# A change to a kernel

A Trainium2 kernel in Tile. Each change is traced through the code before it is run; then its result is given, and at the end why.

## The inputs

From the reference program:

~~~python
D_MODEL = 1024
BATCH = 1
SEQ = 512
DEPTH = 2
DEC_BATCH = 8
DEC_SEQ = 1
PAST_LEN = 4096
PAGE_SIZE = 128
N_META = 16
HEAD_DIM = 64
D_R = D_MODEL
N_HEADS = D_R // HEAD_DIM
D_C = D_MODEL
CONV_W = 3
LORA_W = 64
LORA_A = 64
LORA_G = 128
D_SHIFT = 3 * D_R + LORA_W + LORA_A + LORA_G
D_PROJ = D_SHIFT + 3 * D_C + 2 * D_MODEL
D_FF = 2816
RMS_EPS = 1e-6
GN_EPS = 64e-5
kernel_name = 'rwkv7_shortconv_macaron_hybrid_step'
_drawn_inputs = setup_inputs
def setup_inputs(seed: int = 0) -> dict:
    key = jax.random.key(seed)
    ks = jax.random.split(key, 28)
    def nrm(k, shape, s):
        return jax.random.normal(k, shape, jnp.float32) * s
    return {
        'x_prompt': nrm(ks[0], (BATCH, SEQ, D_MODEL), 1.0),
        'x_sample': nrm(ks[1], (DEC_BATCH, DEC_SEQ, D_MODEL), 1.0),
        'state_wkv': nrm(ks[2], (DEPTH, DEC_BATCH, N_HEADS, HEAD_DIM, HEAD_DIM), 0.3),
        'state_shift': nrm(ks[3], (DEPTH, DEC_BATCH, D_SHIFT), 1.0),
        'state_conv': nrm(ks[4], (DEPTH, DEC_BATCH, CONV_W - 1, D_C), 1.0),
        'meta_tokens': nrm(ks[5], (N_META, D_MODEL), 1.0),
        'norm_ffn1': 1.0 + nrm(ks[6], (DEPTH, D_MODEL), 0.02),
        'ffn1_w_in': nrm(ks[7], (DEPTH, D_MODEL, 2 * D_FF), D_MODEL ** -0.5),
        'ffn1_w_out': nrm(ks[8], (DEPTH, D_FF, D_MODEL), D_FF ** -0.5),
        'norm_mix': 1.0 + nrm(ks[9], (DEPTH, D_MODEL), 0.02),
        'w_in': nrm(ks[10], (DEPTH, D_MODEL, D_PROJ), D_MODEL ** -0.5),
        'mu_shift': jax.random.uniform(ks[11], (DEPTH, D_SHIFT), jnp.float32),
        'w0': jax.random.uniform(ks[12], (DEPTH, D_R), jnp.float32, minval=-4.0, maxval=1.0),
        'w_w2': nrm(ks[13], (DEPTH, LORA_W, D_R), 0.1 * LORA_W ** -0.5),
        'a0': nrm(ks[14], (DEPTH, D_R), 0.1),
        'w_a2': nrm(ks[15], (DEPTH, LORA_A, D_R), 0.5 * LORA_A ** -0.5),
        'w_g2': nrm(ks[16], (DEPTH, LORA_G, D_R), LORA_G ** -0.5),
        'k_k': 0.85 + nrm(ks[17], (DEPTH, D_R), 0.02),
        'k_a': 1.0 + nrm(ks[18], (DEPTH, D_R), 0.02),
        'r_k': nrm(ks[19], (DEPTH, N_HEADS, HEAD_DIM), 0.1),
        'lnx_w': 1.0 + nrm(ks[20], (DEPTH, D_R), 0.02),
        'lnx_b': nrm(ks[21], (DEPTH, D_R), 0.02),
        'conv_w': nrm(ks[22], (DEPTH, CONV_W, D_C), CONV_W ** -0.5),
        'w_o': nrm(ks[23], (DEPTH, D_MODEL, D_MODEL), D_MODEL ** -0.5),
        'norm_ffn2': 1.0 + nrm(ks[24], (DEPTH, D_MODEL), 0.02),
        'ffn2_w_in': nrm(ks[25], (DEPTH, D_MODEL, 2 * D_FF), D_MODEL ** -0.5),
        'ffn2_w_out': nrm(ks[26], (DEPTH, D_FF, D_MODEL), D_FF ** -0.5),
        'norm_final': 1.0 + nrm(ks[27], (D_MODEL,), 0.02),
    }
def setup_inputs(seed=0):
    import zlib
    import numpy as np
    out = dict(_drawn_inputs(seed))
    spreads = {}
    factors = {'norm_ffn1': 3.418,
     'w_w2': 6.672,
     'k_k': 84.484,
     'lnx_w': 27.487,
     'lnx_b': 27.08,
     'norm_ffn2': 5.359,
     'norm_final': 30.072,
     'r_k': 4.176}
    for name, (base, spread) in spreads.items():
        noise = np.random.default_rng([zlib.crc32(name.encode()), seed]).standard_normal(out[name].shape)
        drawn = base * np.exp(spread * noise) if base else spread * noise
        out[name] = __import__('jax').numpy.asarray(drawn.astype(out[name].dtype))
    for name, factor in factors.items():
        out[name] = (out[name] * factor).astype(out[name].dtype)
    return out
~~~

## The kernel

This version passes the check below. Parts that the changes do not touch are left out, as marked.

~~~python
from contextlib import ExitStack
import concourse.bass as bass
import concourse.tile as tile
from concourse import mybir
F32 = mybir.dt.float32
F32R = mybir.dt.float32r
AF = mybir.ActivationFunctionType
ALU = mybir.AluOpType
AX = mybir.AxisListType
PSUM = bass.MemoryType.PSUM
DRAM = bass.MemoryType.DRAM
P = 128
DEPTH = 2
NMETA = 16
SEQ = 512
L = NMETA + SEQ
NB = 8
NT = L + NB
H2 = NT // 2
KD = 8
FFT = 22
GROUPS = [(0, 8), (8, 8), (16, 6)]
C = 48
NC = L // C
D = 64
QW = 2 * C + D
MW = QW + 2 * C
NMV = 3
RW = C + D
NH = 16
INV_V = ()
FSCHED = [1, 1, 1, 1, 0, 1, 1, 1, 1]
RMS_EPS = 1e-6
GN_EPS = 64e-5
CDEC = 0.6065306597126334
_PC = {}
_o = 0
for _n, _w in (("g1", 8), ("gm", 8), ("g2", 8), ("mu", 26), ("w0", 8), ("a0", 8), ("kk", 8), ("ka", 8),
               ("rk", 8), ("lnw", 8), ("lnb", 8), ("cw", 24)):
    _PC[_n] = (_o, _w)
    _o += _w
NPAR = _o
def v2(ap):
    return ap.rearrange("p (a b) -> p a b", a=2)
def c3(ap):
    return ap.rearrange("p (c t) -> p c t", c=NC)
class Build:
    def __init__(self, ctx, tc, io):
        self.ctx, self.tc, self.nc, self.io = ctx, tc, tc.nc, io
    def consts(self):
        nc, tc = self.nc, self.tc
        cp = self.cp = self.ctx.enter_context(tc.tile_pool(name="cp", bufs=1))
        self.wp = self.ctx.enter_context(tc.tile_pool(name="wp", bufs=2))
        self.dp = self.ctx.enter_context(tc.tile_pool(name="dp", bufs=1, space=DRAM))
        cc = self.io["consts"]
        self.cst = {}
        off = 0
        for n, w in CONSTS:
            t = cp.tile([P, w], F32, name="c_" + n)
            nc.sync.dma_start(out=t, in_=cc[:, off:off + w])
            self.cst[n] = t
            off += w
        self.par = []
        for l in range(DEPTH):
            t = cp.tile([P, NPAR], F32, name=f"par{l}")
            nc.sync.dma_start(out=t, in_=self.io["params"][l])
            self.par.append(t)
        self.gfin = cp.tile([P, KD], F32, name="gfin")
        nc.sync.dma_start(out=self.gfin, in_=self.io["gfin"])
        self.bias = {}
        for n, v in (("eps", RMS_EPS), ("neps", -0.5 * RMS_EPS), ("gneps", GN_EPS)):
            t = cp.tile([P, 1], F32, name="b_" + n)
            nc.vector.memset(t, v)
            self.bias[n] = t
        self.R = cp.tile([P, NT], F32, name="R")
        self.XD = self.dp.tile([P, KD, NT], F32, name="XD")
    def pcol(self, l, n, i):
        o, w = _PC[n]
        return self.par[l][:, o + i:o + i + 1]
    def load_split(self, src, n, lo_eng=None):
        nc, wp = self.nc, self.wp
        rt = wp.tile([P, 1024], F32, tag="raw", name="raw")
        raw = rt[:, :n]
        nc.sync.dma_start(out=raw, in_=src)
        hi = wp.tile([P, 1024], F32R, tag="hi", name="hi")
        nc.scalar.activation(out=hi[:, :n], in_=raw, func=AF.Copy)
        lo = wp.tile([P, 1024], F32R, tag="lo", name="lo")
        (lo_eng or nc.vector).tensor_tensor(out=lo[:, :n], in0=raw, in1=hi[:, :n].bitcast(F32), op=ALU.subtract)
        return hi, lo
    def mm3(self, acc, hi, lo, ah, al, nk, c0=0):
        nc = self.nc
        for k in range(nk):
            w = slice((c0 + k) * P, (c0 + k + 1) * P)
            for i, (a, b) in enumerate(((hi, ah), (hi, al), (lo, ah))):
                for s in range(2):
                    nc.tensor.matmul(out=acc[:, s, :H2], lhsT=a[:, w], rhs=b[:, k, s * H2:(s + 1) * H2],
                                     start=(k == 0 and i == 0), stop=(k == nk - 1 and i == 2))
    def rms_rstd(self, pool, psp, X, out):
        nc = self.nc
        acc = None
        for k in range(KD):
            sq = pool.tile([P, NT], F32, tag="t1", name="sq")
            nc.scalar.activation(out=sq, in_=X[:, k, :], func=AF.Square)
            if acc is None:
                acc = sq
            else:
                a2 = pool.tile([P, NT], F32, tag="q", name="sqa")
                nc.gpsimd.tensor_tensor(out=a2, in0=acc, in1=sq, op=ALU.add)
                acc = a2
        ss = psp.tile([P, 2, 512], F32, tag="ps", name="ss")
        for s in range(2):
            nc.tensor.matmul(out=ss[:, s, :H2], lhsT=self.cst["ones"], rhs=acc[:, s * H2:(s + 1) * H2],
                             start=True, stop=True)
        rt = pool.tile([P, NT], F32, tag="sg", name="rt")
        nc.scalar.activation(out=v2(rt), in_=ss[:, :, :H2], func=AF.Sqrt, scale=1.0 / 1024, bias=self.bias["eps"])
        mh = pool.tile([P, NT], F32, tag="q2", name="mh")
        nc.scalar.activation(out=v2(mh), in_=ss[:, :, :H2], func=AF.Identity, scale=-0.5 / 1024,
                             bias=self.bias["neps"])
        r0 = pool.tile([P, NT], F32, tag="h", name="r0")
        nc.vector.reciprocal(out=r0, in_=rt)
        ra = pool.tile([P, NT], F32, tag="sg", name="ra")
        nc.vector.tensor_tensor(out=ra, in0=r0, in1=r0, op=ALU.mult)
        rb = pool.tile([P, NT], F32, tag="q2", name="rb")
        nc.vector.tensor_tensor(out=rb, in0=ra, in1=mh, op=ALU.mult)
        nc.vector.scalar_tensor_tensor(out=out, in0=rb, scalar=1.5, in1=r0, op0=ALU.add, op1=ALU.mult)
    def prep(self, pool, psp, X, l, gname):
        nc = self.nc
        xh = self.act.tile([P, KD, NT], F32R, tag="xh", name="xh")
        xl = self.act.tile([P, KD, NT], F32R, tag="xl", name="xl")
        for k in range(KD):
            g = self.pcol(l, gname, k)
            nc.scalar.activation(out=xh[:, k, :], in_=X[:, k, :], func=AF.Copy, scale=g)
            nc.vector.scalar_tensor_tensor(out=xl[:, k, :], in0=X[:, k, :], scalar=g, in1=xh[:, k, :].bitcast(F32),
                                           op0=ALU.mult, op1=ALU.subtract)
        self.rms_rstd(pool, psp, X, self.R)
        return xh, xl
    def ffn(self, sp, psp, X, w1, w2, l, gname):
        nc = self.nc
        xh, xl = self.prep(sp, psp, X, l, gname)
        R = self.R
        hs = {}
        def ffin(gi):
            f0, nf = GROUPS[gi]
            hh = sp.tile([P, 8, NT], F32R, tag="hh", name="hh")
            hl = sp.tile([P, 8, NT], F32R, tag="hl", name="hl")
            for j in range(nf):
                whi, wlo = self.load_split(w1[f0 + j, 0], 1024)
                ag = psp.tile([P, 2, 512], F32, tag="ps", name="ag")
                self.mm3(ag, whi, wlo, xh, xl, KD)
                t1 = sp.tile([P, NT], F32, tag="t1", name="t1")
                nc.vector.tensor_tensor(out=v2(t1), in0=ag[:, :, :H2], in1=v2(R), op=ALU.mult)
                sg = sp.tile([P, NT], F32, tag="sg", name="sg")
                nc.scalar.activation(out=sg, in_=t1, func=AF.Sigmoid)
                q = sp.tile([P, NT], F32, tag="q", name="q")
                nc.gpsimd.tensor_tensor(out=q, in0=t1, in1=sg, op=ALU.mult)
                q2 = sp.tile([P, NT], F32, tag="q2", name="q2")
                nc.gpsimd.tensor_tensor(out=q2, in0=q, in1=R, op=ALU.mult)
                whi, wlo = self.load_split(w1[f0 + j, 1], 1024)
                au = psp.tile([P, 2, 512], F32, tag="ps", name="au")
                self.mm3(au, whi, wlo, xh, xl, KD)
                h = sp.tile([P, NT], F32, tag="h", name="h")
                nc.vector.tensor_tensor(out=v2(h), in0=au[:, :, :H2], in1=v2(q2), op=ALU.mult)
                nc.scalar.activation(out=hh[:, j, :], in_=h, func=AF.Copy)
                nc.vector.tensor_tensor(out=hl[:, j, :], in0=h, in1=hh[:, j, :].bitcast(F32), op=ALU.subtract)
            hs[gi] = (hh, hl)
        def ffout(gi):
            f0, nf = GROUPS[gi]
            hh, hl = hs.pop(gi)
            for m in range(KD):
                whi, wlo = self.load_split(w2[m, :, f0 * P:(f0 + nf) * P], nf * P)
                a = psp.tile([P, 2, 512], F32, tag="ps", name="a")
                self.mm3(a, whi, wlo, hh, hl, nf)
                nc.vector.scalar_tensor_tensor(out=v2(X[:, m, :]), in0=a[:, :, :H2], scalar=0.5, in1=v2(X[:, m, :]),
                                               op0=ALU.mult, op1=ALU.add)
        ffin(0)
        ffin(1)
# ... lines 177 to 180 left out
    def mixer(self, l, xh, xl, mD, mS):
        tc, nc, io, cst, R = self.tc, self.nc, self.io, self.cst, self.R
        V, G, A, T, S = nc.vector, nc.gpsimd, nc.scalar, nc.tensor, nc.sync
        pc = lambda n, i: self.pcol(l, n, i)
        with ExitStack() as ctx:
            pp = ctx.enter_context(tc.tile_pool(name=f"mx{l}", bufs=1))
            psp = ctx.enter_context(tc.tile_pool(name=f"mps{l}", bufs=2, space=PSUM))
            dd = ctx.enter_context(tc.tile_pool(name=f"mdr{l}", bufs=2, space=DRAM))
            def tmp(name, n=544, bufs=7):
                return pp.tile([P, n], F32, tag="tA", name=name, bufs=bufs)
            def tmf(name, n=544):
                return pp.tile([P, n], F32, tag="tF", name=name, bufs=4)
            def tmg(name, n=L):
                return pp.tile([P, n], F32, tag="tG", name=name, bufs=1)
            omu = pp.tile([P, 26], F32, name="omu")
            o, _ = _PC["mu"]
            V.tensor_scalar(out=omu, in0=self.par[l][:, o:o + 26], scalar1=-1.0, scalar2=1.0, op0=ALU.mult, op1=ALU.add)
            nkk = pp.tile([P, 8], F32, name="nkk")
            o, _ = _PC["kk"]
            V.tensor_scalar(out=nkk, in0=self.par[l][:, o:o + 8], scalar1=-1.0, scalar2=None, op0=ALU.mult)
            oka = pp.tile([P, 8], F32, name="oka")
            o, _ = _PC["ka"]
            V.tensor_scalar(out=oka, in0=self.par[l][:, o:o + 8], scalar1=-1.0, scalar2=1.0, op0=ALU.mult, op1=ALU.add)
            def prow(n, w=8):
                o, _ = _PC[n]
                return self.par[l][:, o:o + w]
            sst = pp.tile([P, 2, NB], F32, name="sst")
            S.dma_start(out=sst, in_=io["sshift"][l][:, 24:])
            scv = tmp("scv")[:, :KD * 2 * NB].rearrange("p (a j b) -> p a j b", a=KD, j=2)
            S.dma_start(out=scv, in_=io["sconv"][l])
            NS = pp.tile([P, 26, 1 + NB], F32, name="NS")
            cs0 = pp.tile([P, KD, NB], F32, name="cs0")
# ... lines 213 to 218 left out
            CVP = pp.tile([P, KD, 2], F32, name="CVP")
            CVS = pp.tile([P, KD, 2, NB], F32, name="CVS")
            G.tensor_copy(out=CVS[:, :, 0, :], in_=scv[:, :, 1, :])
            SGA = pp.tile([P, 2, KD, NB], F32, name="SGA")
            GSs = pp.tile([P, KD, NB], F32, name="GSs")
            MBs = pp.tile([P, KD, NB], F32, name="MBs")
            mvs = []
            for i in range(NMV):
                mv = pp.tile([P, 6, MW], F32, name=f"mv{i}")
                G.tensor_copy(out=mv[:, :, 2 * C:QW], in_=cst["id2"].unsqueeze(1).to_broadcast([P, 6, D]))
                mvs.append(mv)
            BK = pp.tile([P, NC, 2 * C], F32, name="BK")
# ... lines 231 to 233 left out
            for i in range(2):
                t = pp.tile([P, NC, 2 * C], F32, name=f"Yd{i}")
                G.memset(t, 0.0)
                yds.append(t)
            def mname(c):
                return "mask" if c % 2 == 0 else "mask2"
            def mvc(mv, c):
                o = (c % 2) * 2 * C
                return mv[:, c // 2, o:o + QW]
            def order(c):
                return (0, C, 2 * C) if c % 2 == 0 else (D + C, D, 0)
            def proj(i):
                hi, lo = self.load_split(io["w_in"][l, i], 1024)
                acc = psp.tile([P, 2, 512], F32, tag="ps", name="acc")
                self.mm3(acc, hi, lo, xh, xl, KD)
                return acc
            def shift(i, acc, out, sample=None, dup=False):
                ps = tmp("ps_")
                V.memset(ps[:, 0:1], 0.0)
# ... lines 253 to 266 left out
            def split_act(src, name):
                h = pp.tile([P, 1, NT], F32R, name=name + "h")
                lo = pp.tile([P, 1, NT], F32R, name=name + "l")
                A.activation(out=h[:, 0, :], in_=src, func=AF.Copy)
                V.tensor_tensor(out=lo[:, 0, :], in0=src, in1=h[:, 0, :].bitcast(F32), op=ALU.subtract)
                return h, lo
# ... lines 273 to 283 left out
            SPL = [(0, 6), (6, 11)]
            PCS = [(0, 2, 4), (1, 3, 5), (6, 8, 10), (7, 9)]
            def stage_k(p):
# ... lines 287 to 289 left out
                acc = psp.tile([P, 2, 512], F32, tag="ps", name="acc")
# ... lines 291 to 293 left out
                acc = psp.tile([P, 2, 512], F32, tag="ps", name="acc")
# ... lines 295 to 305 left out
                pe = s["pe"] = pp.tile([P, NC], F32, tag="pe", name="pe", bufs=NMV)
                G.tensor_copy(out=pe.unsqueeze(2), in_=pm[:, :, C:C + 1])
                def chunks(t, o, par):
                    n = 6 - par
                    return t[:, 0:n, o:o + C]
                def halves(ap, par):
                    return ap[:, par::2, :]
                ip = tmp("ip")
# ... lines 314 to 319 left out
                for c0, c1 in SPL:
                    w = psp.tile([P, 512], F32, tag="wk", name="wn")
# ... lines 322 to 340 left out
                GT = c3(tmp("GT")[:, :L])
                GR = pp.tile([P, NC * RW + 16], F32, tag="GR", name="GR", bufs=NMV)
# ... lines 343 to 345 left out
                for cs in PCS:
                    n = len(cs)
                    w = psp.tile([P, 512], F32, tag="wk", name="wg")
# ... lines 349 to 357 left out
                td = dd.tile([2, NC, C, C], F32, tag="td", name="td")
                for h in range(2):
                    S.dma_start(out=td[h].rearrange("c s t -> s c t"), in_=GT[h * C:(h + 1) * C, :, :])
                HC = C // 2
                Ta = pp.tile([P, HC, C], F32, name="Ta")
                Tb = pp.tile([P, HC, HC], F32, name="Tb")
# ... lines 364 to 367 left out
                NP = 88
                X = pp.tile([P, C // 4, C], F32, name="Xinv")
                pr = pp.tile([P, 176], F32, name="pr")
                E = V if p in INV_V else G
# ... lines 372 to 379 left out
                xd = dd.tile([2, NC, C, C], F32, tag="xd", name="xd")
# ... lines 381 to 388 left out
                kt = s["kt"] = pp.tile([P, L], F32, tag="kt", name="kt", bufs=2)
                G.tensor_tensor(out=kt, in0=kh[:, :L], in1=ip[:, :L], op=ALU.mult)
                rk = s["rk"] = pp.tile([P, L], F32, tag="rk", name="rk", bufs=2)
                G.tensor_tensor(out=rk, in0=r[:, :L], in1=kh[:, :L], op=ALU.mult)
            def stage_v(p):
# ... lines 394 to 398 left out
                v = pp.tile([P, NC, 2, C], F32, name="v")
                shift(16 + p, proj(16 + p), v, dup=True)
                P1 = pp.tile([P, NC, QW], F32, tag="P1", name="P1", bufs=2)
                s["P1"] = P1
                for cs in PCS:
                    n = len(cs)
                    w = psp.tile([P, 512], F32, tag="wk", name="wv")
                    for i, c in enumerate(cs):
                        T.transpose(w[:2 * C, i * P:(i + 1) * P], v[:, c].rearrange("p a t -> p (a t)"), cst["id"])
                    Vd = pp.tile([P, 3, P], F32, tag="Vd", name="Vd", bufs=2)
                    V.tensor_tensor(out=Vd[:2 * C, :n, :], in0=w[:2 * C, :n * P].rearrange("p (c q) -> p c q", c=n),
                                    in1=cst["mv"][:2 * C].unsqueeze(1).to_broadcast([2 * C, n, P]), op=ALU.mult)
                    w = psp.tile([P, 512], F32, tag="wk", name="wg")
                    for i, c in enumerate(cs):
                        T.matmul(out=w[:2 * C, i * QW:(i + 1) * QW], lhsT=BK[:, c, :], rhs=mvc(mv, c), start=True, stop=True)
                    G2 = pp.tile([P, 3, QW], F32, tag="G2", name="G2", bufs=1)
                    mk = cst[mname(cs[0])][:2 * C].unsqueeze(1).to_broadcast([2 * C, n, QW])
                    V.tensor_tensor(out=G2[:2 * C, :n, :], in0=w[:2 * C, :n * QW].rearrange("p (c q) -> p c q", c=n), in1=mk, op=ALU.mult)
                    w = psp.tile([P, 512], F32, tag="wk", name="wp")
# ... lines 418 to 423 left out
                bv = pp.tile([P, L], F32, tag="bv", name="bv", bufs=2)
                for c0, c1 in SPL:
                    w = psp.tile([P, 512], F32, tag="wk", name="wb")
# ... lines 427 to 430 left out
            def chain(p):
# ... lines 432 to 435 left out
                for c in range(NC):
                    o1, o2, o3 = order(c)
                    cq = psp.tile([P, 512], F32, tag=tg, name="cq", bufs=1)
                    rh = pp.tile([P, 2, C], F32, tag="rh", name="rh", bufs=2)
# ... lines 440 to 449 left out
                    rd = pp.tile([P, P], F32, tag="rd", name="rd", bufs=2)
                    V.tensor_tensor(out=rd[:2 * C], in0=ct[:2 * C, 0:P], in1=cst["mv"][:2 * C], op=ALU.mult)
                    T.matmul(out=ct[:2 * C, P:2 * P], lhsT=Yd[:2 * C, c, :], rhs=rd[:2 * C], **gc)
                    ud = pp.tile([P, P], F32, tag="ud", name="ud", bufs=2)
# ... lines 454 to 456 left out
                    sx = pp.tile([P, 2, D], F32, tag="sx", name="sx", bufs=2)
# ... lines 458 to 461 left out
                    sd = pp.tile([P, P], F32, tag="sd" + tg, name="sd", bufs=2)
# ... lines 463 to 465 left out
            def gnorm(p):
# ... lines 467 to 469 left out
                for par in range(2):
                    n, o = 6 - par, order(par)[1]
                    w = psp.tile([P, 512], F32, tag=f"c{p % 2}", name="wm", bufs=1)
                    T.matmul(out=w[:, :n * C], lhsT=cst["cen"], rhs=P1[:, par::2, o:o + C], start=True, stop=True)
                    A.activation(out=c3(yc)[:, par::2, :], in_=w[:, :n * C].rearrange("p (c t) -> p c t", c=n), func=AF.Copy)
                for c0, c1 in SPL:
                    n, ts = (c1 - c0) * C, slice(c0 * C, c1 * C)
                    sq = pp.tile([P, 6 * C], F32, tag="tH", name="sq", bufs=1)
                    A.activation(out=sq[:, :n], in_=yc[:, ts], func=AF.Square)
                    w = psp.tile([P, 512], F32, tag=f"c{p % 2}", name="wm", bufs=1)
# ... lines 480 to 485 left out
            def stage_f(p):
                s = pers[p]
                acc = proj(34 + p)
                gc = tmf("gc")
                V.tensor_tensor(out=v2(gc[:, :NT]), in0=acc[:, :, :H2], in1=v2(R), op=ALU.mult)
                acc = proj(42 + p)
                hc = tmf("hc")
                V.tensor_tensor(out=v2(hc[:, :NT]), in0=acc[:, :, :H2], in1=v2(R), op=ALU.mult)
                u = tmf("u")
                V.memset(u[:, 0:2], 0.0)
                G.tensor_tensor(out=u[:, 2:2 + NT], in0=gc[:, :NT], in1=hc[:, :NT], op=ALU.mult)
                G.tensor_copy(out=CVP[:, p, :], in_=u[:, L:L + 2])
                G.tensor_copy(out=CVS[:, p, 1, :], in_=u[:, 2 + L:2 + NT])
                z = tmf("z")
                A.activation(out=z[:, :NT], in_=u[:, 2:2 + NT], func=AF.Copy, scale=pc("cw", 16 + p))
                V.scalar_tensor_tensor(out=z[:, :L], in0=u[:, 1:1 + L], scalar=pc("cw", 8 + p), in1=z[:, :L], op0=ALU.mult, op1=ALU.add)
                V.scalar_tensor_tensor(out=z[:, :L], in0=u[:, 0:L], scalar=pc("cw", p), in1=z[:, :L], op0=ALU.mult, op1=ALU.add)
                G.tensor_tensor(out=z[:, L:NT], in0=z[:, L:NT], in1=cs0[:, p, :], op=ALU.add)
                acc = proj(26 + p)
                gb = tmf("gb")
                V.tensor_tensor(out=v2(gb[:, :NT]), in0=acc[:, :, :H2], in1=v2(R), op=ALU.mult)
                G.tensor_tensor(out=z[:, :NT], in0=z[:, :NT], in1=gb[:, :NT], op=ALU.mult)
                acc = proj(58 + p)
                tb = tmf("tb")
                V.tensor_tensor(out=v2(tb[:, :NT]), in0=acc[:, :, :H2], in1=v2(R), op=ALU.mult)
                A.activation(out=tb[:, :NT], in_=tb[:, :NT], func=AF.Sigmoid)
                mb = s["mb"] = pp.tile([P, NT], F32, tag="mb", name="mb", bufs=1)
                G.tensor_tensor(out=mb[:, :NT], in0=z[:, :NT], in1=tb[:, :NT], op=ALU.mult)
                acc = proj(50 + p)
                ta = tmf("ta")
                V.tensor_tensor(out=v2(ta[:, :NT]), in0=acc[:, :, :H2], in1=v2(R), op=ALU.mult)
                A.activation(out=ta[:, :NT], in_=ta[:, :NT], func=AF.Sigmoid)
                hi, lo = self.load_split(io["w_lora"][l, p][:, 256:384], 128)
                acc = psp.tile([P, 2, 512], F32, tag="ps", name="acc")
                self.mm3(acc, hi, lo, lgh, lgl, 1)
                gs = s["gs"] = pp.tile([P, NT], F32, tag="gs", name="gs", bufs=1)
                V.tensor_tensor(out=v2(gs[:, :NT]), in0=acc[:, :, :H2], in1=v2(ta[:, :NT]), op=ALU.mult)
                G.tensor_copy(out=GSs[:, p, :], in_=gs[:, L:NT])
                G.tensor_copy(out=MBs[:, p, :], in_=mb[:, L:NT])
            def stage_m(p):
                s = pers.pop(p)
                mb, gs = s["mb"], s["gs"]
                V.scalar_tensor_tensor(out=gs[:, :L], in0=s["ya"], scalar=pc("lnb", p), in1=gs[:, :L], op0=ALU.add, op1=ALU.mult)
                G.tensor_tensor(out=mb[:, :L], in0=mb[:, :L], in1=gs[:, :L], op=ALU.add)
                S.dma_start(out=mD[p], in_=mb[:, :L])
            def sample():
                sm = [tmp("sm0"), tmp("sm1")]
                used = [0]
                def t8(name):
                    i, j = divmod(used[0], 8)
                    used[0] += 1
                    return sm[i][:, j * 64:(j + 1) * 64].rearrange("p (a b) -> p a b", a=KD)
                V6 = tmp("V6")[:, :KD * 6 * NB].rearrange("p (a i b) -> p a i b", a=KD, i=6)
                w_, kh_, v_, na_, bb_, r_ = (V6[:, :, i, :] for i in range(6))
                sst = tmp("sst")[:, :24 * NB].rearrange("p (a b) -> p a b", a=24)
                S.dma_start(out=sst, in_=io["sshift"][l][:, :24])
                omu8 = lambda t0: b8(omu[:, t0:t0 + 8])
                mu8 = lambda t0: b8(prow("mu", 26)[:, t0:t0 + 8])
                t, k = t8("t"), t8("k")
                for t0, dst in ((0, r_), (8, k), (16, v_)):
                    G.tensor_tensor(out=dst, in0=NS[:, t0:t0 + 8, 1:], in1=omu8(t0), op=ALU.mult)
                    G.tensor_tensor(out=t, in0=sst[:, t0:t0 + 8, :], in1=mu8(t0), op=ALU.mult)
                    G.tensor_tensor(out=dst, in0=dst, in1=t, op=ALU.add)
                sg_, a_ = SGA[:, 0], SGA[:, 1]
                A.activation(out=w_, in_=sg_, func=AF.Exp, scale=-CDEC)
                kf = t8("kf")
                G.tensor_tensor(out=kf, in0=a_, in1=b8(prow("ka")), op=ALU.mult)
                G.tensor_tensor(out=kf, in0=kf, in1=b8(oka), op=ALU.add)
                G.tensor_tensor(out=kh_, in0=k, in1=kf, op=ALU.mult)
                G.tensor_tensor(out=na_, in0=k, in1=b8(nkk), op=ALU.mult)
                kq = t8("kq")
                A.activation(out=kq, in_=na_, func=AF.Square)
                w = psp.tile([P, 512], F32, tag="wk", name="ws")
                T.matmul(out=w[:, :64], lhsT=cst["bo"], rhs=kq.rearrange("p a b -> p (a b)"), start=True, stop=True)
                rn = t8("rn")
                rnf = rn.rearrange("p a b -> p (a b)")
                V.tensor_scalar(out=rnf, in0=w[:, :64], scalar1=1e-24, scalar2=None, op0=ALU.max)
                V.reciprocal(out=rnf, in_=rnf)
                G.tensor_tensor(out=rn, in0=rn, in1=a_, op=ALU.mult)
                V.scalar_tensor_tensor(out=bb_, in0=na_, scalar=-1.0, in1=rn, op0=ALU.mult, op1=ALU.mult)
# ... lines 566 to 568 left out
                w = psp.tile([P, 512], F32, tag="wk", name="ws")
                T.matmul(out=w[:, :64], lhsT=cst["bo"], rhs=bn.rearrange("p a b -> p (a b)"), start=True, stop=True)
                V.tensor_tensor(out=bn, in0=w[:, :64].rearrange("p (a b) -> p a b", a=KD), in1=v_, op=ALU.mult)
                vd = dd.tile([6 * NB, KD * P], F32, tag="vd", name="vd", bufs=1)
                for q in range(2):
                    w = psp.tile([P, 512], F32, tag="wk", name="ws")
                    for i in range(4):
                        T.transpose(w[:48, i * P:(i + 1) * P], V6[:, q * 4 + i].rearrange("p a b -> p (a b)"), cst["id"])
                    vt = tmf("vt")[:, :512]
                    V.tensor_copy(out=vt[:48], in_=w[:48])
                    S.dma_start(out=vd[:, q * 512:(q + 1) * 512], in_=vt[:48])
                VB = tmp("VB")[:, :6 * D].rearrange("p (i d) -> p i d", i=6)
                for i in range(6):
                    S.dma_start(out=VB[:, i, :], in_=vd[i * NB:(i + 1) * NB].rearrange("b (h d) -> (b h) d", d=D))
                SV = 8
                y, sa = sm[1][:, 384:448], sm[1][:, 448:512]
                bv_ = lambda i: VB[:, i, :].unsqueeze(1).to_broadcast([P, SV, D])
                for q in range(D // SV):
                    vs = slice(q * SV, (q + 1) * SV)
                    stf = tmf("st")[:, :SV * D]
                    st = stf.rearrange("p (a b) -> p a b", a=SV)
                    S.dma_start(out=stf, in_=io["swkv"][l][:, q * SV * D:(q + 1) * SV * D])
                    t1 = tmf("t1")[:, :SV * D].rearrange("p (a b) -> p a b", a=SV)
                    G.tensor_tensor(out=t1, in0=st, in1=bv_(3), op=ALU.mult)
                    V.tensor_reduce(out=sa[:, vs], in_=t1, op=ALU.add, axis=AX.X)
                    G.tensor_tensor(out=st, in0=st, in1=bv_(0), op=ALU.mult)
                    t2 = tmf("t2")[:, :SV * D].rearrange("p (a b) -> p a b", a=SV)
                    G.tensor_tensor(out=t2, in0=bv_(4), in1=sa[:, vs].unsqueeze(2).to_broadcast([P, SV, D]), op=ALU.mult)
                    G.tensor_tensor(out=st, in0=st, in1=t2, op=ALU.add)
                    t3 = tmf("t3")[:, :SV * D].rearrange("p (a b) -> p a b", a=SV)
                    G.tensor_tensor(out=t3, in0=bv_(1), in1=VB[:, 2, vs].unsqueeze(2).to_broadcast([P, SV, D]), op=ALU.mult)
                    G.tensor_tensor(out=st, in0=st, in1=t3, op=ALU.add)
                    S.dma_start(out=io["o_sswkv"][l][:, q * SV * D:(q + 1) * SV * D], in_=stf)
                    t4 = tmf("t4")[:, :SV * D].rearrange("p (a b) -> p a b", a=SV)
                    G.tensor_tensor(out=t4, in0=st, in1=bv_(5), op=ALU.mult)
                    V.tensor_reduce(out=y[:, vs], in_=t4, op=ALU.add, axis=AX.X)
                yd = dd.tile([NB, KD * P], F32, tag="yd", name="yd", bufs=1)
                S.dma_start(out=yd.rearrange("b (h d) -> (b h) d", d=D), in_=y)
                w = psp.tile([P, 512], F32, tag="wk", name="ws")
                for q in range(2):
                    yb = tmf("yb")
                    S.dma_start(out=yb[:NB, :512], in_=yd[:, q * 512:(q + 1) * 512])
                    for i in range(4):
                        j = q * 4 + i
                        T.transpose(w[:, j * NB:(j + 1) * NB], yb[:NB, i * P:(i + 1) * P], cst["id"][:NB, :NB])
                ys = t8("ys")
                f = lambda ap: ap.rearrange("p a b -> p (a b)")
                V.tensor_copy(out=f(ys), in_=w[:, :64])
                w = psp.tile([P, 512], F32, tag="wk", name="ws")
                T.matmul(out=w[:, :64], lhsT=cst["cen"], rhs=f(ys), start=True, stop=True)
                A.activation(out=f(ys), in_=w[:, :64], func=AF.Copy)
                sq = t8("sq")
                A.activation(out=f(sq), in_=f(ys), func=AF.Square)
                w = psp.tile([P, 512], F32, tag="wk", name="ws")
                T.matmul(out=w[:, :64], lhsT=cst["bo64"], rhs=f(sq), start=True, stop=True)
                A.activation(out=f(sq), in_=w[:, :64], func=AF.Ln, bias=self.bias["gneps"])
                A.activation(out=f(sq), in_=f(sq), func=AF.Exp, scale=-0.5)
                V.tensor_tensor(out=ys, in0=ys, in1=sq, op=ALU.mult)
                V.tensor_tensor(out=ys, in0=ys, in1=b8(prow("lnw")), op=ALU.mult)
                V.tensor_tensor(out=ys, in0=ys, in1=bn, op=ALU.add)
                V.tensor_tensor(out=ys, in0=ys, in1=b8(prow("lnb")), op=ALU.add)
                return ys
            def sample_m(ys):
                V.tensor_tensor(out=ys, in0=ys, in1=GSs, op=ALU.mult)
                V.tensor_tensor(out=ys, in0=ys, in1=MBs, op=ALU.add)
                S.dma_start(out=mS, in_=ys)
                S.dma_start(out=io["o_shift"][l], in_=NS)
                S.dma_start(out=io["o_convp"][l], in_=CVP)
                S.dma_start(out=io["o_convs"][l], in_=CVS)
            fdone = 0
            mdone = 0
            stage_k(0)
            for p in range(KD + 1):
                if p >= 1:
                    chain(p - 1)
                    gnorm(p - 1)
                for j in range(FSCHED[p] + 1):
                    while mdone < min(p, fdone):
                        stage_m(mdone)
                        mdone += 1
                    if j == 0:
                        if p + 1 < KD:
                            stage_k(p + 1)
                        if p < KD:
                            stage_v(p)
                        if p == KD - 1:
                            ys = sample()
                    if j < FSCHED[p]:
                        stage_f(fdone)
                        fdone += 1
            sample_m(ys)
    def wo(self, l, X, psp, pool, mD, mS):
        nc = self.nc
        mh = self.act.tile([P, KD, NT], F32R, tag="xh", name="mh")
        ml = self.act.tile([P, KD, NT], F32R, tag="xl", name="ml")
        for p in range(KD):
            m = pool.tile([P, NT], F32, tag="t1", name="m")
            nc.sync.dma_start(out=m[:, :L], in_=mD[p])
            nc.sync.dma_start(out=m[:, L:], in_=mS[:, p, :])
            nc.scalar.activation(out=mh[:, p, :], in_=m, func=AF.Copy)
            nc.vector.tensor_tensor(out=ml[:, p, :], in0=m, in1=mh[:, p, :].bitcast(F32), op=ALU.subtract)
        for j in range(KD):
            nc.sync.dma_start(out=X[:, j, :], in_=self.XD[:, j, :])
            hi, lo = self.load_split(self.io["w_o"][l, j], 1024)
            a = psp.tile([P, 2, 512], F32, tag="ps", name="a")
            self.mm3(a, hi, lo, mh, ml, KD)
            nc.vector.tensor_tensor(out=v2(X[:, j, :]), in0=a[:, :, :H2], in1=v2(X[:, j, :]), op=ALU.add)
    def build(self):
        tc, nc, io = self.tc, self.nc, self.io
        self.consts()
        self.act = self.ctx.enter_context(tc.tile_pool(name="act", bufs=1))
        mD = [self.dp.tile([KD, P, L], F32, name=f"mD{l}") for l in range(DEPTH)]
        mS = [self.dp.tile([P, KD, NB], F32, name=f"mS{l}") for l in range(DEPTH)]
        for l in range(DEPTH + 1):
            with ExitStack() as ctx:
                sp = ctx.enter_context(tc.tile_pool(name=f"ff{l}", bufs=2))
                psp = ctx.enter_context(tc.tile_pool(name=f"fps{l}", bufs=3, space=PSUM))
                X = sp.tile([P, KD, NT], F32, name="X", bufs=1)
                if l == 0:
                    for k in range(KD):
                        nc.sync.dma_start(out=X[:, k, :], in_=io["x"][:, k, :])
                else:
                    self.wo(l - 1, X, psp, sp, mD[l - 1], mS[l - 1])
                    self.ffn(sp, psp, X, io["f2_in"][l - 1], io["f2_out"][l - 1], l - 1, "g2")
                if l < DEPTH:
                    self.ffn(sp, psp, X, io["f1_in"][l], io["f1_out"][l], l, "g1")
                    xh, xl = self.prep(sp, psp, X, l, "gm")
                    for k in range(KD):
                        nc.sync.dma_start(out=self.XD[:, k, :], in_=X[:, k, :])
                else:
                    self.rms_rstd(sp, psp, X, self.R)
                    for k in range(KD):
                        t = sp.tile([P, NT], F32, tag="t1", name="yo")
                        nc.vector.scalar_tensor_tensor(out=t, in0=X[:, k, :], scalar=self.gfin[:, k:k + 1], in1=self.R,
                                                       op0=ALU.mult, op1=ALU.mult)
                        nc.sync.dma_start(out=io["o_y"][:, k, :], in_=t)
            if l < DEPTH:
                self.mixer(l, xh, xl, mD[l], mS[l])
CONSTS = [("id", 128), ("id2", 64), ("ones", 128), ("bo", 128), ("bo64", 128), ("cen", 128), ("mask", QW), ("mask2", QW), ("mv", 128),
          ("rst", L)]
def _consts():
    import numpy as np
    f = np.float32
    o = {}
    o["id"] = np.eye(P, dtype=f)
    o["id2"] = np.concatenate([np.eye(D, dtype=f)] * 2)
    o["ones"] = np.ones((P, P), f)
    hb = np.arange(P) // D
    o["bo"] = (hb[:, None] == hb[None]).astype(f)
    o["bo64"] = o["bo"] / f(D)
    o["cen"] = np.eye(P, dtype=f) - o["bo64"]
    m = np.ones((P, QW), f)
    s = np.arange(P) % C
    t = np.arange(C)
    m[:, :C] = t[None] > s[:, None]
    m[:, C:2 * C] = t[None] >= s[:, None]
    o["mask"] = m
    o["mask2"] = np.concatenate([m[:, 2 * C:], m[:, C:2 * C], m[:, :C]], axis=1)
    o["mv"] = ((np.arange(P) // C)[:, None] == hb[None]).astype(f)
    o["rst"] = np.broadcast_to((np.arange(L) % C != 0).astype(f), (P, L))
    return np.concatenate([o[n] for n, _ in CONSTS], axis=1)
def _xid():
    import numpy as np
    x = np.zeros((88, C // 4, C), np.float32)
    for p in range(88):
        for j in range(C // 4):
            x[p, j, 4 * j + p // 22] = 1
    return x.reshape(88, -1)
_OUTS = {
    "o_y": (P, KD, NT),
# ... lines 739 to 744 left out
def layout(i):
    import numpy as np
    c = np.ascontiguousarray
    fm = lambda a: c(a.T.reshape(-1, P, a.shape[0]).transpose(1, 0, 2))
    col = lambda a: a.reshape(DEPTH, -1, P).transpose(0, 2, 1)
    def wt(w, n):
        dd, k, m = w.shape
        return w.reshape(dd, k // P, P, m // P, P).transpose(0, 3, 2, 1, 4).reshape(dd, m // P, P, k)
    d = {}
    x = np.concatenate([i["meta_tokens"], i["x_prompt"][0], i["x_sample"][:, 0]], axis=0)
    d["x"] = fm(x)
    for n in ("1", "2"):
        w = wt(i[f"ffn{n}_w_in"], None)
        d[f"f{n}_in"] = c(w.reshape(DEPTH, 2, FFT, P, 1024).transpose(0, 2, 1, 3, 4))
        d[f"f{n}_out"] = c(wt(i[f"ffn{n}_w_out"], None))
    d["w_in"] = c(wt(i["w_in"], None))
    d["w_o"] = c(wt(i["w_o"], None))
    lw = i["w_w2"].reshape(DEPTH, 64, KD, P).transpose(0, 2, 1, 3)
    la = i["w_a2"].reshape(DEPTH, 64, KD, P).transpose(0, 2, 1, 3)
# ... lines 764 to 775 left out
    d["xid"] = _xid()
    return d
def unlayout(r):
    import numpy as np
    c = np.ascontiguousarray
    y = r["o_y"].transpose(2, 1, 0).reshape(NT, 1024)
# ... lines 782 to 784 left out
    sh = r["o_shift"]
    return (c(y[NMETA:L][None]), c(y[L:][:, None]), c(sp),
            c(sh[:, :, :, 0].transpose(0, 2, 1).reshape(DEPTH, 1, -1)),
            c(r["o_convp"].transpose(0, 3, 2, 1).reshape(DEPTH, 1, 2, 1024)),
# ... lines 789 to 791 left out
def kernel(**inputs):
    import numpy as np
    import concourse.bacc as bacc
    from concourse.bass_utils import run_bass_kernel_spmd
    nc = bacc.Bacc("TRN2", target_bir_lowering=False, num_devices=1)
    arrays, io = {}, {}
    for n, a in layout({k: np.asarray(v) for k, v in inputs.items()}).items():
        arrays["in_" + n] = a
        io[n] = nc.dram_tensor("in_" + n, a.shape, mybir.dt.from_np(a.dtype), kind="ExternalInput").ap()
    for n, s in _OUTS.items():
        io[n] = nc.dram_tensor("out_" + n, s, F32, kind="ExternalOutput").ap()
    with tile.TileContext(nc) as tc:
        with ExitStack() as ctx:
            Build(ctx, tc, io).build()
    r = run_bass_kernel_spmd(nc, [arrays], core_ids=[0])
    return unlayout({n: np.asarray(r.results[0]["out_" + n]) for n in _OUTS})
~~~

## The check

Each version is built for the chip and then run in the instruction-level simulator with its race detector on. The run must end, and the outputs must be finite and agree with the reference within bounds. A version can fail by a data race, a semaphore race, a deadlock, NaN or inf, wrong values, a read of memory that it has not written, or a refusal by the build. The simulator fills memory that was never written with NaN and refuses most reads of bytes that still belong to an earlier tile. Tile gives a tile its slot at its first write; tiles of one tag take their slots in the order in which the code first writes them, while other ready work may be reordered; a deadlock over slots is found when the kernel is built. The race detector takes semaphore waits and drains, with what follows from them, as order. Queue order serves between TensorE's matmuls and transposes, except in the row-tile case below; on another engine it does not order a compute instruction's write after an earlier compute instruction's read, whatever the distance. It also counts as data races, when nothing orders them, two engines on one PSUM bank and 32-partition quadrant, reads included; two matmuls from different row tiles of one tiling mode into one bank and quadrant; and two Pool instructions in which different Q7 cores both read or both write the same 16 partitions, the cores being counted from each operand's start partition. A wait on an engine's compute instruction covers its earlier compute instructions. Most reads of SBUF or PSUM bytes last written under another tensor's name are refused, padding included.

## Change 1, to the kernel above

~~~diff
--- before.py
+++ after.py
@@ -1,3 +1,4 @@
+import heapq
 from contextlib import ExitStack
 import concourse.bass as bass
 import concourse.tile as tile
@@ -40,13 +41,183 @@
     _PC[_n] = (_o, _w)
     _o += _w
 NPAR = _o
+TABLES = {AF.Exp: 0, AF.Tanh: 0, AF.Sigmoid: 2, AF.Sqrt: 3, AF.Ln: 5}
+ENGINES = ("tensor", "vector", "scalar", "gpsimd", "sync")
+class Op:
+    __slots__ = ("seq", "eng", "fn", "args", "kw", "cost", "lat", "npred", "succ", "ready", "prio", "tiles", "first",
+                 "tab")
+class Slots:
+    def __init__(self, bufs, gate):
+        self.bufs, self.gate, self.line, self.held, self.waiting = bufs, gate, [], {}, []
+class Life:
+    def __init__(self, slots):
+        self.slots, self.left, self.fin = slots, 0, 0.0
+class Engine:
+    def __init__(self, sched, name):
+        self.sched, self.name = sched, name
+    def __getattr__(self, fn):
+        return lambda *a, **k: self.sched.add(self.name, fn, a, k)
+class Sched:
+    HOP = 0.2
+    DMA_FIXED = 1.8
+    DMA_RATE = 3.6e5
+    def __init__(self, tc):
+        self.nc = tc.nc
+        for e in ENGINES:
+            setattr(self, e, Engine(self, e))
+        self.ops, self.acc, self.free, self.slots, self.life = [], {}, {}, {}, {}
+        self.table, self.end, self.boost = None, 0.0, 0
+    @staticmethod
+    def box(ap):
+        t = ap.tensor
+        dims = [tuple(x) for x in ap.ap]
+        if t.space == DRAM:
+            return 0, 1, ap.offset, ap.offset + sum((n - 1) * s for s, n in dims) + 1
+        w = 1
+        for n in t.shape[1:]:
+            w *= n
+        p, f = divmod(ap.offset, w)
+        return p, p + dims[0][1], f, f + sum((n - 1) * s for s, n in dims[1:]) + 1
+    @staticmethod
+    def width(ap):
+        n = 1
+        for x in ap.shape[1:]:
+            n *= x
+        return n
+    def price(self, eng, fn, out, ins, kw):
+        n = self.width(out)
+        if fn == "dma_start":
+            return 0.48, self.DMA_FIXED + 4 * n * out.shape[0] / self.DMA_RATE
+        if eng == "tensor":
+            if fn == "transpose" or kw.get("is_transpose"):
+                return n / 1200, self.HOP
+            return n / 2400 * (1 if ins[0].dtype == F32R else 4), self.HOP
+        if eng == "vector":
+            if fn == "reciprocal":
+                return 0.12 + n * 6.16e-3, self.HOP
+            if fn == "tensor_reduce":
+                n = self.width(ins[0])
+            return (0.13 if len(ins) > 2 else 0.07) + n / 960, self.HOP
+        if eng == "scalar":
+            psum = any(x.tensor.space == PSUM for x in ins + [out])
+            return (0.05 if psum else 0.095) + (0.09 if "scale" in kw else 0) + n / 1200, self.HOP
+        return 0.15 + n * 2.1e-3, self.HOP
+    def add(self, eng, fn, args, kw):
+        o = Op()
+        o.seq, o.eng, o.fn, o.args, o.kw = len(self.ops), eng, fn, args, kw
+        out = kw["out"] if "out" in kw else args[0]
+        ins = [x for x in list(args) + list(kw.values()) if hasattr(x, "tensor") and x is not out]
+        o.cost, o.lat = self.price(eng, fn, out, ins, kw)
+        o.tab = TABLES.get(kw.get("func")) if eng == "scalar" else None
+        o.succ, o.ready, o.prio, o.first, o.tiles, o.npred = [], 0.0, o.seq - self.boost, [], [], 0
+        preds = {}
+        for ap, wr in [(x, False) for x in ins] + [(out, True)]:
+            t = ap.tensor
+            if not hasattr(t, "tag_meta"):
+                continue
+            n = t.name
+            if n not in self.acc:
+                self.acc[n] = [], []
+                if t.space != DRAM:
+                    key = str(t.cap_key)
+                    if key not in self.slots:
+                        self.slots[key] = Slots(t.bufs or t.tag_meta.bufs, self.end)
+                    self.life[n] = Life(self.slots[key])
+                    self.slots[key].line.append(n)
+                    o.first.append(n)
+            if n not in o.tiles:
+                o.tiles.append(n)
+                if n in self.life:
+                    lf = self.life[n]
+                    lf.left += 1
+                    if n in lf.slots.held:
+                        lf.slots.held[n] = None
+            b = self.box(ap)
+            writes, reads = self.acc[n]
+            for c, q in writes + reads if wr else writes:
+                if c[0] < b[1] and b[0] < c[1] and c[2] < b[3] and b[2] < c[3]:
+                    preds[id(q)] = q
+            if wr:
+                for a in (writes, reads):
+                    a[:] = [x for x in a if not (b[0] <= x[0][0] and x[0][1] <= b[1] and b[2] <= x[0][2] and x[0][3] <= b[3])]
+                writes.append((b, o))
+            else:
+                reads.append((b, o))
+        for q in preds.values():
+            if q is o:
+                continue
+            if q.succ is None:
+                self.follow(q, o)
+            else:
+                q.succ.append(o)
+                o.npred += 1
+        self.ops.append(o)
+    @staticmethod
+    def follow(q, o):
+        o.ready = max(o.ready, q.ready + (0.0 if q.eng == o.eng and q.fn != "dma_start" else q.lat))
+    def offer(self, o):
+        for n in o.first:
+            s = self.life[n].slots
+            if s.line[0] != n or len(s.held) >= s.bufs and all(x is None for x in s.held.values()):
+                s.waiting.append(o)
+                return
+        first, o.first = o.first, []
+        for n in first:
+            s = self.life[n].slots
+            s.line.pop(0)
+            o.ready = max(o.ready, s.gate)
+            if len(s.held) >= s.bufs:
+                old = min((x for x in s.held if s.held[x] is not None), key=s.held.get)
+                o.ready = max(o.ready, s.held.pop(old))
+            s.held[n] = None
+        heapq.heappush(self.wait[o.eng], (o.ready, o.seq, o))
+        for n in first:
+            self.retry(self.life[n].slots)
+    def retry(self, s):
+        again, s.waiting = s.waiting, []
+        for o in again:
+            self.offer(o)
+    def flush(self):
+        self.wait = {e: [] for e in ENGINES}
+        avail = {e: [] for e in ENGINES}
+        for o in self.ops:
+            if o.npred == 0:
+                self.offer(o)
+        for _ in range(len(self.ops)):
+            t, e = min((max(self.free.get(e, 0.0), 0.0 if avail[e] else self.wait[e][0][0]), e)
+                       for e in ENGINES if avail[e] or self.wait[e])
+            while self.wait[e] and self.wait[e][0][0] <= t:
+                o = heapq.heappop(self.wait[e])[2]
+                heapq.heappush(avail[e], (o.prio, o.seq, o))
+            o = heapq.heappop(avail[e])[2]
+            c = o.cost
+            if o.tab is not None and o.tab != self.table:
+                c, self.table = c + 1.28, o.tab
+            self.free[e] = o.ready = t + c
+            self.end = max(self.end, o.ready)
+            getattr(getattr(self.nc, e), o.fn)(*o.args, **o.kw)
+            succ, o.succ = o.succ, None
+            for q in succ:
+                self.follow(o, q)
+                q.npred -= 1
+                if q.npred == 0:
+                    self.offer(q)
+            for n in o.tiles:
+                if n in self.life:
+                    lf = self.life[n]
+                    lf.left -= 1
+                    lf.fin = max(lf.fin, o.ready + o.lat)
+                    if lf.left == 0:
+                        lf.slots.held[n] = lf.fin
+                        self.retry(lf.slots)
+        self.ops = []
 def v2(ap):
     return ap.rearrange("p (a b) -> p a b", a=2)
 def c3(ap):
     return ap.rearrange("p (c t) -> p c t", c=NC)
 class Build:
     def __init__(self, ctx, tc, io):
-        self.ctx, self.tc, self.nc, self.io = ctx, tc, tc.nc, io
+        self.ctx, self.tc, self.nc, self.io = ctx, tc, Sched(tc), io
     def consts(self):
         nc, tc = self.nc, self.tc
         cp = self.cp = self.ctx.enter_context(tc.tile_pool(name="cp", bufs=1))
@@ -657,6 +828,7 @@
                         stage_f(fdone)
                         fdone += 1
             sample_m(ys)
+            nc.flush()
     def wo(self, l, X, psp, pool, mD, mS):
         nc = self.nc
         mh = self.act.tile([P, KD, NT], F32R, tag="xh", name="mh")
@@ -675,6 +847,7 @@
             nc.vector.tensor_tensor(out=v2(X[:, j, :]), in0=a[:, :, :H2], in1=v2(X[:, j, :]), op=ALU.add)
     def build(self):
         tc, nc, io = self.tc, self.nc, self.io
+        self.ctx.enter_context(tc.manual_schedule())
         self.consts()
         self.act = self.ctx.enter_context(tc.tile_pool(name="act", bufs=1))
         mD = [self.dp.tile([KD, P, L], F32, name=f"mD{l}") for l in range(DEPTH)]
@@ -702,6 +875,7 @@
                         nc.vector.scalar_tensor_tensor(out=t, in0=X[:, k, :], scalar=self.gfin[:, k:k + 1], in1=self.R,
                                                        op0=ALU.mult, op1=ALU.mult)
                         nc.sync.dma_start(out=io["o_y"][:, k, :], in_=t)
+                nc.flush()
             if l < DEPTH:
                 self.mixer(l, xh, xl, mD[l], mS[l])
 CONSTS = [("id", 128), ("id2", 64), ("ones", 128), ("bo", 128), ("bo64", 128), ("cen", 128), ("mask", QW), ("mask2", QW), ("mv", 128),
~~~

### Trace

1. The diff, hunk by hunk.
 - `import heapq`: no memory.
 - `TABLES`, `ENGINES`, `Op`, `Slots`, `Life`, `Engine`, `Sched`: Python that records each engine call, orders it, and replays it on the real engines. It adds no instruction, tile, bank or semaphore.
 - `Build.__init__`: `self.nc` becomes `Sched(tc)`, so every call through `nc.vector`, `nc.sync` and so on is recorded.
 - `mixer`: `nc.flush()` after `sample_m(ys)`.
 - `build`: `tc.manual_schedule()` is entered before `consts`, and `nc.flush()` follows each ff phase.

2. Is any call made while its pool is already closed? The mixer's flush stands at the indent of `sample_m(ys)`, inside `with ExitStack() as ctx`. The flush in `build` stands at the indent of `if l < DEPTH:`, also inside its `with`. The calls of `consts` run at the first flush, with `cp` and `wp` still open in `self.ctx`. The last phase (l = 2) flushes after the `o_y` writes. Nothing stays recorded and unissued.

3. Are operands missed by the recorder? `out` comes from `kw["out"]` or `args[0]`; this covers `memset(t, v)` and `T.transpose(w, v, id)`. Every other value with `.tensor` is an input, so AP-valued `scale`, `bias` and `scalar` count. For `V.reciprocal(out=rnf, in_=rnf)` the input is the same object and is dropped, but the write test looks at `writes + reads`, so the earlier writer is still a predecessor. A second output would be counted as a read; no printed call has one. `lo_eng or nc.vector` yields an `Engine`, which is truthy, so it is recorded too.

4. Are the boxes sound? For `acc[:, 1, :H2]` on `[P, 2, 512]`, w = 1024 and the offset is 512, so the box is partitions 0 to 128, columns 512 to 776. For `GT[h * C:(h + 1) * C]` with h = 1, the partition is 48 and the count 48. For `w[:2 * C, P:2 * P]` the box is 0 to 96, 128 to 256. A step of 0 in a broadcast adds nothing. A strided view such as `P1[:, par::2, ...]` gives a bounding box, which only adds edges. DRAM uses the flat span, also an over-estimate.

5. Does the pruning lose an edge? A write removes older entries whose boxes lie within its own. Each removed operation overlapped it and was put in `preds` first. A later operation that overlaps the removed box overlaps the new one too, hence follows it and, through it, the removed one. A strided write that does not truly cover its box is safe for the same reason.

6. Edges across flushes: an issued operation has `succ = None`, so `follow` alone sets a time and no count is raised. Its instruction has been replayed already, and the next flush comes after it. The synchronisation is still derived from the replayed instructions, so a changed order does not by itself drop a semaphore.

7. Slots: can a new tile be written while all slots of its tag have pending users? `offer` requires `s.line[0] == n`, and either fewer than `bufs` held or one held entry that is not None. An entry becomes a number only at `left == 0`, when every recorded user has been issued. For `raw` with 2 slots: the first two enter at once; the third waits until the activation and the subtract on the first have been issued. A tile carried over, such as `xh` from `prep(..., "gm")` into the mixer, is reset by `lf.slots.held[n] = None` when its new user is recorded. Then `mh`, on the one-slot tag `xh`, waits for the mixer's matmuls.

8. Can the list scheduling itself get stuck, leaving `min` with no engine? Take the oldest unissued operation: its predecessors are issued and its tile heads its line. It is blocked only if `bufs` tiles still have users later in the code. Printed places: `tF` has 4, and gc, hc, u, z precede gb, but gc and hc end at the write of `u`. `mb` and `gs` have 1: at p = 1 `stage_m(0)` precedes `stage_f(1)`; at p = 4 nothing is made; at p = 5 `stage_f(4)` is followed by `stage_m(4)` at j = 1; p = 8 ends with f(7), m(7). In `rms_rstd`, `t1` holds at most two. These close; the `tA` users in stage_k are partly left out.

9. DRAM tiles, `td` and `xd` among them, are excluded from `Slots` by `if t.space != DRAM`. Could the first write of td for pair p + 2 be issued before the reads of td for pair p? td(p) is read for the inversion, whose `Ta` has one slot. GR has 3 slots (`bufs=NMV`) and so does `pe`; `pe` of p + 2 waits for the release of `pe` of p - 1. The reader lines are left out, but if those users lie in chain, inversion p - 1 is over by then, and the td(p) read has long been ready with the smaller `seq` on sync. `vd` and `yd` are written once per pool. No failure is shown.

10. PSUM written-bits: edges go by columns, so two groups in one bank may be interleaved anew. By the Trainium skill's PSUM page, `first_mm` clears the bits of the whole 2 KiB bank in the quadrants written; a group left open would then be overwritten. `mm3` gives `acc[:, s]` a bank for each s, 512 fp32, one group per bank; its 24 matmuls (at `nk` = 8) chain on one box. `ss` is the same. The `wg`, `wm`, `ws` groups printed are single matmuls with `start=True, stop=True`; clearing bits leaves their data. In chain, `rd` reads `ct[:, 0:P]` before the matmul into `P:2 * P`, a data edge. The `gc` flags and the matmuls into `wp` are left out, so an open group there cannot be judged.

11. Bank conflicts: a VectorE read of `w` while TensorE fills other columns has no edge in `Sched`, but replay goes through the tracker that serialises two engines on one bank. Row tiles: the printed matmuls start at partition 0, for example `yb[:NB]` and `rd[:2 * C]`. TensorE pairs therefore keep queue order.

12. Flow through DRAM: `mD`, `mS` and `XD` are tracked by name; `wo` reads them after the mixer's flush. The `io` arrays are untracked, but inputs are only read, and each printed output piece is written once. No input is rewritten.

13. Weighing: boxes, pruning, slots and flush places keep each printed dependence. The riskiest new access is the reordered matmul within a shared bank, closed on the printed lines by `start=True, stop=True` groups and by the `ct`→`rd` edge; the unprinted `wp` and `gc` groups remain as risk. The forecast is that the version should pass.

Verdict before the run: it passes the check (chance of passing: 71 in 100).

### Result

The version deadlocked.

~~~text
DeadlockException: Deadlock detected!
Tile acc_4253 (needed by I-5913, InstMatmult from kernel.py::198) is waiting for a slot of tag 'ps' of pool 'mps0' (bufs=2); all of that tag's slots are held by acc_4241, acc_4243.
Tile raw_4296 (needed by I-6001, InstDMACopy from kernel.py::198) is waiting for a slot of tag 'raw' (without tag= or offset=, a tile's tag is its name) of pool 'wp' (bufs=2); all of that tag's slots are held by raw_4262, raw_4284.
If the tiles on a line above must be live at the same time, raise bufs= for their tag or give some of them another tag.
  line 977, in kernel: with tile.TileContext(nc) as tc:
~~~

## Trying a fix

`acc_4253` needs a `ps` slot of `mps0` at I-5913, a matmul, while `acc_4241` and `acc_4243` hold both. `add` puts a tile in `first` only for its first recorded operation, and `offer` tests only `first`. `mm3` records `acc[:, 0, :H2]` first; `acc[:, 1, :H2]` overlaps no earlier box, so it has no predecessor on that tile. While the first matmul waits in `offer`, the second can be replayed without a slot, ahead of TensorE work that the older tiles need. `raw_4296`, at I-6001, behind `raw_4262` and `raw_4284`, is likely the same stall reaching the `hi` and `lo` users. A repair can put every user of a tile behind its first recorded operation. Doing so in `add` also covers `ss`, the packed transposes into `w`, `mv` and other tiles written in pieces.

~~~diff
--- before.py
+++ after.py
@@ -124,4 +124,5 @@
                         self.slots[key] = Slots(t.bufs or t.tag_meta.bufs, self.end)
                     self.life[n] = Life(self.slots[key])
+                    self.life[n].head = o
                     self.slots[key].line.append(n)
                     o.first.append(n)
@@ -131,4 +132,5 @@
                     lf = self.life[n]
                     lf.left += 1
+                    preds[id(lf.head)] = lf.head
                     if n in lf.slots.held:
                         lf.slots.held[n] = None
~~~

Every later user now waits until the operation that takes the slot has been replayed, so no SBUF or PSUM tile can be written outside its line. The new edges run from older to newer recorded operations and close no cycle; an operation that is its own head is skipped. No tile or byte is added. Left over is a fault in values or races that the deadlock hid. A pass is more likely than not. Chance of passing: 77 in 100.

The patched version passed the check.

The run confirms that holding every user behind `lf.head` ends the deadlock and that the values pass; the patched version was not run on a chip. The patch cures the fault and keeps the replayed scheduling. It gives up issuing an independent part of a tile before its head, even where a slot is free. `td` and `xd` stay outside `Slots`; the build and the run showed no failure from that. That the `raw` line was the same stall agrees with the pass, but no run tested it alone.

## Why change 1 failed

The deciding rule is the one stated under the check: a tile takes its slot at its first write, whichever recorded operation makes it. The kernel before change 1 had no `Sched`; Tile did the ordering and gave the slots together, so no separate gate could disagree with them.

On a chip. The build stops while the instructions are being ordered, so no program exists and nothing reaches a chip.

The trace in hindsight. Step 7 went wrong. It asked whether a new tile can be written while its slots are taken, and answered with "`offer` requires `s.line[0] == n`". That test stands inside `for n in o.first`, and `o.first.append(n)` runs only under `if n not in self.acc`. It was assumed that the first recorded operation on a tile is issued before every other user of it.

Step 4 computed the s = 1 box, and step 10 said of the 24 matmuls for each s that they chain on one box, yet neither asked what joins the two chains. In the failing version no edge runs from the s = 0 chain to the s = 1 chain on that tile; only the later read of the whole tile waits for both. Step 4's end column is also wrong: NT = 536 and H2 = 268, so the box ends at 780, not 776.

Step 8 argued only that the list scheduling cannot get stuck. It did not ask whether the replayed order suits Tile's own slots. Step 13 counted the slots among what holds and named the reordered matmul within a shared bank as the riskiest access; the first rests on step 7, and the second looked at the bank's bits where the slot was at stake.

Step 6's point that synchronisation is derived anew says nothing of slots.

To carry over. When a kernel replays its own order under a slot allocator, check that whichever operation writes a tile first in the replayed order has passed the slot test. Holding every other user, writers of disjoint parts included, behind one tested operation is one way to get this. A gate on the first recorded writer alone does not make it the first one issued.
